# Expert output evacuation split between the scalar and vector engines, with request-major rows and 64-row scatter products

A Trainium2 kernel in raw Bass, reviewed for correctness before it was run.

## The reference

~~~python
import math
import jax, jax.numpy as jnp
from jax import lax
import numpy as np
D_MODEL = 2048
BATCH = 1
SEQ = 256
DEPTH = 1
DEC_BATCH = 1
DEC_SEQ = 256
PAST_LEN = 128
GRID_W = 64
NA_HEADS = 8
NA_HEAD_DIM = 128
NA_WIN_H = 8
NA_WIN_W = 16
MLA_HEADS = 8
Q_LORA = 512
KV_LORA = 512
NOPE_DIM = 128
ROPE_DIM = 64
V_DIM = 128
ROPE_BASE = 10000.0
Q_BLOCK = 128
N_EXPERTS = 16
EC_CAPACITY = 2
EXPERT_FF = 1024
EPS = 1e-6
NA_WIDTH = NA_HEADS * NA_HEAD_DIM
MLA_WIDTH = MLA_HEADS * V_DIM
MIX_WIDTH = NA_WIDTH + MLA_WIDTH
QK_DIM = NOPE_DIM + ROPE_DIM
P_TOTAL = 3 * NA_WIDTH + Q_LORA + KV_LORA + ROPE_DIM
SPLITS = (NA_WIDTH, 2 * NA_WIDTH, 3 * NA_WIDTH, 3 * NA_WIDTH + Q_LORA, 3 * NA_WIDTH + Q_LORA + KV_LORA)
kernel_name = 'hymba_na_mla_expert_choice_encoder'
def rmsnorm(x, g):
    xf = x.astype(jnp.float32)
    y = xf * lax.rsqrt(jnp.mean(xf * xf, axis=-1, keepdims=True) + EPS)
    return (y * g.astype(jnp.float32)).astype(x.dtype)
def rope_tables(S):
    t = jnp.arange(S)
    row = (t // GRID_W).astype(jnp.float32)
    col = (t % GRID_W).astype(jnp.float32)
    nf = ROPE_DIM // 4
    inv = 1.0 / (ROPE_BASE ** (jnp.arange(nf, dtype=jnp.float32) / nf))
    ar = row[:, None] * inv
    ac = col[:, None] * inv
    return (jnp.cos(ar), jnp.sin(ar), jnp.cos(ac), jnp.sin(ac))
def rotate_half(x, cos, sin):
    x1, x2 = jnp.split(x, 2, axis=-1)
    return jnp.concatenate([x1 * cos - x2 * sin, x2 * cos + x1 * sin], axis=-1)
def rope_2d(x, tabs):
    cr, sr, cc, sc = [t.astype(x.dtype) for t in tabs]
    if x.ndim == 4:
        cr, sr, cc, sc = cr[:, None], sr[:, None], cc[:, None], sc[:, None]
    a = ROPE_DIM // 2
    return jnp.concatenate([rotate_half(x[..., :a], cr, sr), rotate_half(x[..., a:], cc, sc)], axis=-1)
def neighbourhood_attention(q, k, v, rpb):
    B, S, H, D = q.shape
    rows = S // GRID_W
    kh = min(NA_WIN_H, rows)
    kw = NA_WIN_W
    qg = q.reshape(B, rows, GRID_W, H, D)
    kg = k.reshape(B, rows, GRID_W, H, D)
    vg = v.reshape(B, rows, GRID_W, H, D)
    cols = np.arange(GRID_W)
    cstart = np.clip(cols - kw // 2, 0, GRID_W - kw)
    cidx = jnp.asarray(cstart[:, None] + np.arange(kw))
    coff = jnp.asarray(cstart[:, None] + np.arange(kw) - cols[:, None] + (NA_WIN_W - 1))
    scale = D ** -0.5
    def row_block(r):
        rs = jnp.clip(r - kh // 2, 0, rows - kh)
        ks = lax.dynamic_slice_in_dim(kg, rs, kh, axis=1)
        vs = lax.dynamic_slice_in_dim(vg, rs, kh, axis=1)
        kwin = ks[:, :, cidx]
        vwin = vs[:, :, cidx]
        qr = lax.dynamic_index_in_dim(qg, r, axis=1, keepdims=False)
        s = jnp.einsum('bchd,bicjhd->bhcij', qr, kwin).astype(jnp.float32) * scale
        roff = rs + jnp.arange(kh) - r + (NA_WIN_H - 1)
        bias = rpb[:, roff[None, :, None], coff[:, None, :]]
        s = s + bias.astype(jnp.float32)[None]
        p = jax.nn.softmax(s.reshape(B, H, GRID_W, kh * kw), axis=-1)
        p = p.reshape(B, H, GRID_W, kh, kw).astype(v.dtype)
        return jnp.einsum('bhcij,bicjhd->bchd', p, vwin)
    o = lax.map(row_block, jnp.arange(rows))
    return o.transpose(1, 0, 2, 3, 4).reshape(B, S, H * D)
def dense_bidirectional_attention(q, k, v):
    B, S, H, _ = q.shape
    nq = S // Q_BLOCK
    scale = QK_DIM ** -0.5
    qb = q.reshape(B, nq, Q_BLOCK, H, QK_DIM).transpose(1, 0, 2, 3, 4)
    def block(qi):
        s = jnp.einsum('bqhd,bkhd->bhqk', qi, k).astype(jnp.float32) * scale
        p = jax.nn.softmax(s, axis=-1).astype(v.dtype)
        return jnp.einsum('bhqk,bkhd->bqhd', p, v)
    o = lax.map(block, qb)
    return o.transpose(1, 0, 2, 3, 4).reshape(B, S, H * V_DIM)
def expert_choice_ffn(h, w_router, w_gate, w_up, w_down):
    N, D = h.shape
    cap = EC_CAPACITY * N // N_EXPERTS
    aff = jax.nn.softmax((h @ w_router).astype(jnp.float32), axis=-1)
    gates, idx = lax.top_k(aff.T, cap)
    xe = h[idx]
    hid = jax.nn.silu(jnp.einsum('ecd,edf->ecf', xe, w_gate)) * jnp.einsum('ecd,edf->ecf', xe, w_up)
    ye = jnp.einsum('ecf,efd->ecd', hid, w_down) * gates[..., None].astype(h.dtype)
    return jnp.zeros_like(h).at[idx.reshape(-1)].add(ye.reshape(-1, D))
def hybrid_layer(x, norm1_g, w_in, na_q_norm, na_k_norm, na_rpb, q_a_norm, w_q_up, kv_a_norm, w_kv_up,
                 mla_qn_norm, mla_qr_norm, mla_kn_norm, mla_kr_norm, na_out_norm, mla_out_norm, w_out,
                 norm2_g, w_router, w_gate, w_up, w_down):
    B, S, D = x.shape
    tabs = rope_tables(S)
    xn = rmsnorm(x, norm1_g)
    proj = xn @ w_in
    q_na, k_na, v_na, q_lat, kv_lat, k_pe = jnp.split(proj, SPLITS, axis=-1)
    q_na = rmsnorm(q_na.reshape(B, S, NA_HEADS, NA_HEAD_DIM), na_q_norm)
    k_na = rmsnorm(k_na.reshape(B, S, NA_HEADS, NA_HEAD_DIM), na_k_norm)
    v_na = v_na.reshape(B, S, NA_HEADS, NA_HEAD_DIM)
    out_na = neighbourhood_attention(q_na, k_na, v_na, na_rpb)
    q = (rmsnorm(q_lat, q_a_norm) @ w_q_up).reshape(B, S, MLA_HEADS, QK_DIM)
    kv = (rmsnorm(kv_lat, kv_a_norm) @ w_kv_up).reshape(B, S, MLA_HEADS, NOPE_DIM + V_DIM)
    q_nope = rmsnorm(q[..., :NOPE_DIM], mla_qn_norm)
    q_pe = rope_2d(rmsnorm(q[..., NOPE_DIM:], mla_qr_norm), tabs)
    k_nope = rmsnorm(kv[..., :NOPE_DIM], mla_kn_norm)
    v_mla = kv[..., NOPE_DIM:]
    k_pe = rope_2d(rmsnorm(k_pe, mla_kr_norm), tabs)
    q_mla = jnp.concatenate([q_nope, q_pe], axis=-1)
    k_mla = jnp.concatenate([k_nope, jnp.broadcast_to(k_pe[:, :, None, :], (B, S, MLA_HEADS, ROPE_DIM))], axis=-1)
    out_mla = dense_bidirectional_attention(q_mla, k_mla, v_mla)
    mixed = jnp.concatenate([rmsnorm(out_na, na_out_norm), rmsnorm(out_mla, mla_out_norm)], axis=-1)
    h = x + mixed @ w_out
    hn = rmsnorm(h, norm2_g).reshape(B * S, D)
    y = expert_choice_ffn(hn, w_router, w_gate, w_up, w_down).reshape(B, S, D)
    return h + y
def setup_inputs(seed: int = 0) -> dict:
    key = jax.random.key(seed)
    ks = jax.random.split(key, 24)
    f32 = jnp.float32
    L = DEPTH
    def nrm(k, shape, fan_in):
        return jax.random.normal(k, shape, f32) * (fan_in ** -0.5)
    def gain(k, shape):
        return 1.0 + 0.05 * jax.random.normal(k, shape, f32)
    return {
        'x_prompt': jax.random.normal(ks[0], (BATCH, SEQ, D_MODEL), f32),
        'x_sample': jax.random.normal(ks[1], (DEC_BATCH, DEC_SEQ, D_MODEL), f32),
        'norm1_g': gain(ks[2], (L, D_MODEL)),
        'w_in': nrm(ks[3], (L, D_MODEL, P_TOTAL), D_MODEL),
        'na_q_norm': gain(ks[4], (L, NA_HEAD_DIM)),
        'na_k_norm': gain(ks[5], (L, NA_HEAD_DIM)),
        'na_rpb': 0.02 * jax.random.normal(ks[6], (L, NA_HEADS, 2 * NA_WIN_H - 1, 2 * NA_WIN_W - 1), f32),
        'q_a_norm': gain(ks[7], (L, Q_LORA)),
        'w_q_up': nrm(ks[8], (L, Q_LORA, MLA_HEADS * QK_DIM), Q_LORA),
        'kv_a_norm': gain(ks[9], (L, KV_LORA)),
        'w_kv_up': nrm(ks[10], (L, KV_LORA, MLA_HEADS * (NOPE_DIM + V_DIM)), KV_LORA),
        'mla_qn_norm': gain(ks[11], (L, NOPE_DIM)),
        'mla_qr_norm': gain(ks[12], (L, ROPE_DIM)),
        'mla_kn_norm': gain(ks[13], (L, NOPE_DIM)),
        'mla_kr_norm': gain(ks[14], (L, ROPE_DIM)),
        'na_out_norm': gain(ks[15], (L, NA_WIDTH)),
        'mla_out_norm': gain(ks[16], (L, MLA_WIDTH)),
        'w_out': nrm(ks[17], (L, MIX_WIDTH, D_MODEL), MIX_WIDTH),
        'norm2_g': gain(ks[18], (L, D_MODEL)),
        'w_router': nrm(ks[19], (L, D_MODEL, N_EXPERTS), D_MODEL),
        'w_gate': nrm(ks[20], (L, N_EXPERTS, D_MODEL, EXPERT_FF), D_MODEL),
        'w_up': nrm(ks[21], (L, N_EXPERTS, D_MODEL, EXPERT_FF), D_MODEL),
        'w_down': nrm(ks[22], (L, N_EXPERTS, EXPERT_FF, D_MODEL), EXPERT_FF),
    }
def reference(x_prompt, x_sample, norm1_g, w_in, na_q_norm, na_k_norm, na_rpb, q_a_norm, w_q_up, kv_a_norm,
              w_kv_up, mla_qn_norm, mla_qr_norm, mla_kn_norm, mla_kr_norm, na_out_norm, mla_out_norm, w_out,
              norm2_g, w_router, w_gate, w_up, w_down):
    hp = x_prompt
    hs = x_sample
    for l in range(DEPTH):
        lp = (norm1_g[l], w_in[l], na_q_norm[l], na_k_norm[l], na_rpb[l], q_a_norm[l], w_q_up[l], kv_a_norm[l],
              w_kv_up[l], mla_qn_norm[l], mla_qr_norm[l], mla_kn_norm[l], mla_kr_norm[l], na_out_norm[l],
              mla_out_norm[l], w_out[l], norm2_g[l], w_router[l], w_gate[l], w_up[l], w_down[l])
        hp = hybrid_layer(hp, *lp)
        hs = hybrid_layer(hs, *lp)
    return (hp, hs)
_drawn_inputs = setup_inputs
def setup_inputs(seed=0):
    import zlib
    import numpy as np
    out = dict(_drawn_inputs(seed))
    spreads = {}
    factors = {'na_rpb': 3.702,
     'mla_qr_norm': 3.684,
     'mla_kr_norm': 3.103,
     'mla_qn_norm': 4.958,
     'mla_kn_norm': 4.629,
     'norm2_g': 2.785}
    for name, (base, spread) in spreads.items():
        noise = np.random.default_rng([zlib.crc32(name.encode()), seed]).standard_normal(out[name].shape)
        drawn = base * np.exp(spread * noise) if base else spread * noise
        out[name] = __import__('jax').numpy.asarray(drawn.astype(out[name].dtype))
    for name, factor in factors.items():
        out[name] = (out[name] * factor).astype(out[name].dtype)
    return out
~~~

## The kernel before

This version passed the check below.

Parts that the change does not touch are left out, as marked.

~~~python
from contextlib import ExitStack
import numpy as np
import concourse.bass as bass
from concourse import mybir
F32 = mybir.dt.float32
F32R = mybir.dt.float32r
ALU = mybir.AluOpType
ACT = mybir.ActivationFunctionType
AX = mybir.AxisListType
P = 128
D = 2048
KD = D // P
NREQ, SEQ = 2, 256
NT = NREQ * SEQ // P
GRID_W, WIN_W, RPB_H, RPB_W = 64, 16, 15, 31
ROWS = SEQ // GRID_W
HEADS = 8
ROPE = 64
NOPE = 128
EXPERTS, FF = 16, 1024
SLOTS = 2 * SEQ // EXPERTS
PAIRS = EXPERTS // 2
EPS = 1e-6
NA_SCALE = float(P) ** -0.5
MLA_SCALE = float(NOPE + ROPE) ** -0.5
OUTSIDE = -1e30
KB = 1024
COLS, _at = {}, 0
for _name, _n in [("ident", P), ("g1", KD), ("g_naq", 1), ("g_nak", 1), ("g_qa", 4), ("g_kva", 4), ("g_qn", 1),
                  ("g_kn", 1), ("g_mix", KD), ("g2", KD), ("wr", KD * 32), ("iota", SLOTS),
                  ("fold64", ROPE), ("fold16", EXPERTS), ("cos", 2 * ROPE), ("sin", 2 * ROPE),
                  ("g_qr", ROPE), ("g_qr_swap", ROPE), ("g_kr", ROPE), ("g_kr_swap", ROPE)]:
    COLS[_name] = (_at, _n)
    _at += _n
NCONST = _at
NFIRST = P + KD
def hybrid_layer(nc, t_in, outs):
# ... lines 38 to 41 left out
    BASE = 16512
# ... lines 43 to 47 left out
    TOP = [M0]
# ... lines 49 to 83 left out
    cut = nc.dram_tensor("rpb_cut", (HEADS, 2 * ROWS - 1, GRID_W, GRID_W), F32, kind="Internal").ap()
    skewed = nc.dram_tensor("rpb_skewed", (HEADS, 2 * ROWS - 1, GRID_W, GRID_W), F32, kind="Internal").ap()
    ring_at = [S0, Q0 + 32 * KB, R0, R0 + 32 * KB, R0 + 48 * KB, R0 + 16 * KB]
    RING = len(ring_at)
    ring = [at(f"ring{i}", [P, 4096], o) for i, o in enumerate(ring_at)]
    y = at("y", [P, NT, D], Q0)
    extra_at = [Q0, Q0 + 16 * KB, X0 + 16 * KB]
    extra = [at(f"extra{i}", [P, 4096], o) for i, o in enumerate(extra_at)]
    AHEAD = RING + len(extra)
    def packed(offset, limit):
        top = [offset]
        def take(name, shape):
            h = at(name, shape, top[0])
            top[0] += -(-4 * int(np.prod(shape[1:])) // 32) * 32
            assert top[0] <= limit, name
            return h
        return take
    ex = packed(X0, X0 + 16 * KB)
    xe = ex("xe", [P, 2, 512])
    xeT = ex("xeT", [P, 2, 4, P])
    hid = ex("hid", [P, 512])
    hidT = ex("hidT", [P, 4, P])
    gT = ex("gT", [P, NREQ, 2, P])
    gate1h = ex("gate1h", [P, NREQ, 2, 2, NREQ, SLOTS])
    ye = at("ye", [P, D], M0)
    ex = packed(M0, M0 + 8 * KB)
    affT = ex("affT", [32, SEQ])
    maskT = ex("maskT", [32, SEQ])
    rankT = ex("rankT", [32, SEQ])
    codeT = ex("codeT", [32, SEQ])
    lgT = ex("lgT", [P, 512])
    onesT = ex("onesT", [32, SEQ])
    top8 = ex("top8", [32, 4, 8])
    logit = ex("logit", [P, NT, EXPERTS])
    elogit = ex("elogit", [P, NT, EXPERTS])
    rmax = ex("rmax", [P, NT])
    hsum = ex("hsum", [P, NT])
    rsumx = ex("rsumx", [P, NT])
    rinv = ex("rinv", [P, NT])
    scratch = small("scratch", [P, 2048])
    p_sb = [at(f"probs{i}", [P, 2, SEQ], M0 + 2 * KB * i) for i in range(2)]
    pT_sb = [at(f"probsT{i}", [P, 2, 2, P], M0 + 4 * KB + 2 * KB * i) for i in range(2)]
    const = small("const", [P, NCONST])
    ms = small("ms", [P, 32])
    sd = small("sd", [P, 32])
# ... lines 129 to 132 left out
    rden = small("rden", [P, 32, 2])
    pick1h = small("pick1h", [P, 2, 2, SLOTS])
    aff = small("aff", [P, 2, 2, EXPERTS])
    code = small("code", [P, 2, 2, EXPERTS])
    hsum_x = small("hsum_x", [P, NT])
    rs_x = small("rs_x", [P, NT])
# ... lines 139 to 143 left out
    with ctx:
        ps = ctx.enter_context(nc.psum_tensor("ps", [P, 8, 512], F32))
        def sem(name):
            return ctx.enter_context(nc.semaphore(name))
# ... lines 148 to 187 left out
        aff_ready = sem("aff_ready")
        affT_done = sem("affT_done")
        codeT_ready = sem("codeT_ready")
        code_done = sem("code_done")
        y_set = sem("y_set")
        ring_landed = [sem(f"ring_landed{i}") for i in range(RING)]
        extra_landed = [sem(f"extra_landed{i}") for i in range(len(extra))]
        piece_used = sem("piece_used")
        pick_ready = sem("pick_ready")
        gate1h_ready = sem("gate1h_ready")
        gathered = sem("gathered")
        xe_act = sem("xe_act")
        xe_dve = sem("xe_dve")
        xeT_done = sem("xeT_done")
        xeT_ready = sem("xeT_ready")
        silu_ready = sem("silu_ready")
        hid_ready = sem("hid_ready")
        hidT_done = sem("hidT_done")
        hidT_ready = sem("hidT_ready")
        gT_done = sem("gT_done")
        gT_ready = sem("gT_ready")
        ye_ready = sem("ye_ready")
        scattered = sem("scattered")
        y_added = sem("y_added")
        out_landed = sem("out_landed")
        def cc(name, i=0, n=None):
            a, k = COLS[name]
            return const[:, a + i:a + i + (k if n is None else n)]
        ident = cc("ident")
        chunks = []
        def chunk(kind, weights, cols, act, nk, **kw):
            chunks.append(dict(kind=kind, w=weights, cols=cols, act=act, nk=nk, **kw))
        w_in_v = w_in.rearrange("(k p) n -> p k n", p=P)
        w_out_v = w_out.rearrange("(k p) n -> p k n", p=P)
        q_up_v = w_q_up.rearrange("(k p) (h d) -> p k h d", p=P, h=HEADS)
        kv_up_v = w_kv_up.rearrange("(k p) (h d) -> p k h d", p=P, h=HEADS)
        for n, (dst, gain) in enumerate([(qT, "g_naq"), (kT, "g_nak")]):
            for c in range(2):
                chunk("norm", w_in_v[:, :, 1024 * n + 512 * c:1024 * n + 512 * c + 512], 512, actT, KD,
                      dst=dst, head=4 * c, gain=gain, gsize=P, stage=stage_s)
        for c in range(2):
            chunk("v", w_in_v[:, :, 2048 + 512 * c:2560 + 512 * c], 512, actT, KD, dst=v_na, at=512 * c)
        NA_AFTER = len(chunks) - 1
# ... lines 231 to 245 left out
        MLA_AFTER = len(chunks) - 1
        for c in range(4):
            chunk("out", w_out_v[:, :, 512 * c:512 * c + 512], 512, None, KD, at=512 * c)
        NCH = len(chunks)
        pieces = []
        for c, ch in enumerate(chunks):
            steps = [ch["nk"]] if ch["cols"] == ROPE else [2, 2, 4, 4, 4] if c == 0 else [4] * (ch["nk"] // 4)
            k = 0
            for n in steps:
                pieces.append(dict(c=c, k0=k, nk=n, first=k == 0, last=k + n == ch["nk"]))
                k += n
        NP = len(pieces)
        chunk_first = {q["c"]: p for p, q in enumerate(pieces) if q["first"]}
        chunk_last = {q["c"]: p for p, q in enumerate(pieces) if q["last"]}
        OUT0 = chunk_first[MLA_AFTER + 1]
        turns = []
        def turn(nb, split, src, dst, gain=None, rows=P):
            turns.append(dict(nb=nb, split=split, src=src, dst=dst, gain=gain, rows=rows, banks=[4, 5, 6, 7]))
            return len(turns) - 1
        def cols_of(buf, b, w=P):
            return lambda t: buf[:, t, w * b:w * b + w]
        for i in range(4):
            turn(4, True, [cols_of(xt, 4 * i + b) for b in range(4)],
                 [(actT[0][:, 4 * i + b, :], actT[1][:, 4 * i + b, :]) for b in range(4)],
                 [cc("g1", 4 * i + b, 1) for b in range(4)])
        posts, slots, last_turn = 0, 0, {}
        for ch in chunks:
# ... lines 273 to 276 left out
            posts += 1
            slots += ch["stage"] is not None
            ch["freed"] = last_turn.get(id(ch["stg"]))
            stg = ch["stg"]
# ... lines 281 to 327 left out
        TURNED = [sum(q["nb"] for q in turns[:i]) for i in range(len(turns) + 1)]
        BY_ACT = [sum(acts_of(q) for q in turns[:i]) for i in range(len(turns) + 1)]
        BY_DVE = [sum(dves_of(q) for q in turns[:i]) for i in range(len(turns) + 1)]
# ... lines 331 to 341 left out
        EVAC_A = [sum(0 if q["kind"] == "out" else 2 for q in chunks[:c]) for c in range(NCH + 1)]
        EVAC_D = [sum(4 if q["kind"] == "out" else 0 if q["cols"] == ROPE else 2 for q in chunks[:c])
                  for c in range(NCH + 1)]
        PLAIN = [sum(not q["last"] for q in pieces[:p]) for p in range(NP + 1)]
# ... lines 346 to 363 left out
        NU = 2 * HEADS
# ... lines 365 to 378 left out
        ROOTS = {k: i + 1 for k, i in norm_index.items()}
        SQ, NORMED = [], []
# ... lines 381 to 386 left out
        RAW_COUNT = []
# ... lines 388 to 405 left out
        def _(sp):
# ... lines 407 to 428 left out
            def load_biases(heads):
                sp.wait_ge(bias_saved, 32)
                for h in heads:
                    b = bias[h % 2]
                    if h >= 2:
                        sp.wait_ge(bias_used, NREQ * (h - 1))
                    for r in range(ROWS):
                        sp.dma_start(b[64 * (r % 2):64 * (r % 2) + 64, r // 2],
# ... lines 437 to 473 left out
            def load_expert(e):
                if isinstance(e, int) and e == 0:
# ... lines 476 to 487 left out
                    for i in range(AHEAD, 12):
                        sp.wait_ge(piece_used, i - AHEAD + 1)
                        load_piece(0, i)
                else:
                    for i in range(12):
                        early = isinstance(e, int) and e * 12 + i < 2 * AHEAD + RING
                        sp.wait_ge(piece_used, e * 12 + (i + 1 - (AHEAD if early else RING)))
                        load_piece(e, i)
            load_expert(0)
# ... lines 497 to 507 left out
        def _(pool):
# ... lines 509 to 536 left out
            for t in range(NT):
                wait_evacuated(pool, NCH - 1, t)
                pool.wait_ge(piece_used, 2 * AHEAD)
                pool.tensor_copy(y[:, t, :], hid_x[:, t, :]).then_inc(y_set, 1)
        @block.scalar
        def _(act):
            def split_hi(p):
# ... lines 544 to 549 left out
                if chunks[q["c"]]["cols"] == ROPE:
                    dst, src = kpe_halves(p)[0], src.rearrange("p (k n) -> p k n", n=ROPE)
                act.activation(dst, src, ACT.Copy).then_inc(hi_ready, 1)
            def evacuate(c):
                ch = chunks[c]
# ... lines 555 to 560 left out
                if ch["cols"] == ROPE:
                    act.wait_ge(acc_done, NT * c + NT)
                    act.activation(ch["stg"][:, :, ROPE:ROPE + P], ps[:, 0, :].rearrange("p (t n) -> p t n", t=NT),
                                   ACT.Copy).then_inc(evac_act, 1)
                    act.wait_ge(folded, 1)
                    for t in range(NT):
                        last = act.activation(ch["stg"][:, t, 0:ROPE], ps[:, 1, ROPE * t:ROPE * t + ROPE], ACT.Copy,
                                              scale=rs_x[:, t:t + 1])
                    last.then_inc(evac_act, 1)
                    return
                for t in range(NT):
# ... lines 572 to 598 left out
            def attend(first, scale, from_psum):
                for s in range(NU + 1):
# ... lines 601 to 609 left out
                    if s >= 1:
# ... lines 611 to 614 left out
                        act.activation(pT_sb[u % 2][:, :, :, :].rearrange("p k q n -> p (k q n)"),
                                       ps[:, (3, 6)[u % 2], :], ACT.Copy).then_inc(pT_ready, 1)
            def square_outputs(o, key, sums):
                act.wait_ge(norm_done, NORMED[norm_index[key] - 1])
# ... lines 619 to 637 left out
            act.wait_ge(const_landed, 16)
            act.activation(sd[:, 0:1], ident[:, 0:1], ACT.Copy)
            split_hi(0)
            take_turn(0)
            square_x(0)
            for p, q in enumerate(pieces):
# ... lines 644 to 649 left out
                for i in within.get(p, []):
                    take_turn(i)
                if q["last"]:
                    evacuate(q["c"])
                for what, i in after.get(p, []):
# ... lines 655 to 662 left out
                if p - 1 in chunk_last.values() and q["c"] > MLA_AFTER + 1:
                    square_h(q["c"] - MLA_AFTER - 2)
                if q["last"] and q["c"] == NA_AFTER:
                    attend(0, 1.0, False)
                    act.wait_ge(out_ready, 2 * NU)
                    act.wait_ge(pv_done, NU)
                    square_outputs(o_na, "na", ssum[1])
                if q["last"] and q["c"] == MLA_AFTER:
                    take_turn(mix_turns[0])
                    attend(NU, MLA_SCALE, True)
# ... lines 673 to 679 left out
            act.wait_ge(router_done, 1)
            act.activation(lgT[0:64, :], ps[0:64, 6, :], ACT.Copy).then_inc(logitT_act, 1)
            act.wait_ge(logit_max, 1)
            act.activation(elogit[:, :, :], logit[:, :, :], ACT.Exp).then_inc(logit_exp, 1)
            def take_gathered(e):
                act.wait_ge(gathered, 2 * e + 1)
                if not (isinstance(e, int) and e == 0):
                    act.wait_ge(xeT_done, 2 * e - 1)
                act.activation(xe[:, 0, :], ps[:, 4, :], ACT.Copy).then_inc(xe_act, 1)
            def expert(k, i, first=False, more=True):
                e = 2 * k + i
                act.wait_ge(piece_used, 12 * e + 8)
                if not first:
                    act.wait_ge(hidT_done, e)
                act.activation(hid[:, :], ps[:, 0, :], ACT.Silu).then_inc(silu_ready, 1)
                if more:
                    take_gathered(e + 1)
                act.wait_ge(hidT_done, e + 1)
                if not first:
                    act.wait_ge(piece_used, 12 * e)
                act.activation(hidT[:, :, :].rearrange("p c n -> p (c n)"), ps[:, 7, :], ACT.Copy)\
                   .then_inc(hidT_ready, 1)
                if not first and i == 0:
                    act.wait_ge(scattered, 8 * k)
                for h in range(2):
                    act.wait_ge(piece_used, 12 * e + 10 + 2 * h)
                    for n in range(2):
                        q = 2 * h + n
                        act.activation(ye[64 * i:64 * i + 64, 512 * q:512 * q + 512], ps[64 * n:64 * n + 64, 2 + h, :],
                                       ACT.Copy).then_inc(ye_ready, 1)
            take_gathered(0)
            expert(0, 0, first=True)
            expert(0, 1)
            with act.Fori(1, PAIRS - 1) as k:
                expert(k, 0)
                expert(k, 1)
            expert(PAIRS - 1, 0)
            expert(PAIRS - 1, 1, more=False)
        @block.vector
        def _(dve):
            order = [0]
            def then(ins):
                order[0] += 1
                ins.then_inc(dve_order, 1)
                dve.wait_ge(dve_order, order[0])
            def split_lo(p):
                q = pieces[p]
                n = q["nk"] * chunks[q["c"]]["cols"]
                dve.wait_ge(hi_ready, p + 1)
                dst, src, hi = (flat(a)[:, 0:n] for a in (w_lo[p % 2], raw[p % 3], w_hi[p % 2]))
                if chunks[q["c"]]["cols"] == ROPE:
                    (hi, dst), src = kpe_halves(p), src.rearrange("p (k n) -> p k n", n=ROPE)
                dve.tensor_tensor(dst, src, hi.bitcast(F32), ALU.subtract).then_inc(lo_ready, 1)
            def evacuate(c):
                ch = chunks[c]
                if ch.get("freed") is not None:
                    dve.wait_ge(turned, TURNED[ch["freed"] + 1])
                if ch["kind"] == "v":
# ... lines 738 to 759 left out
            def rope(ch):
                heads = ch["cols"] // ROPE
                cos, sin = rope_tab[ch["rope"]]
                for t in range(NT):
# ... lines 764 to 768 left out
                    for b in range(2):
                        last = dve.tensor_tensor(t4[:, :, :, b, :], s4[:, :, :, 1 - b, :],
                                          n4[:, :, b, :].unsqueeze(1).to_broadcast([P, heads, 2, 16]), ALU.mult)
                then(last)
                for t in range(NT):
                    v = ch["stg"][:, t, 0:ch["cols"]].rearrange("p (h d) -> p h d", d=ROPE)
                    last = dve.tensor_tensor(v, v, cos[:, t % 2, :].unsqueeze(1).to_broadcast([P, heads, ROPE]),
                                             ALU.mult)
                then(last)
                for t in range(NT):
                    v = ch["stg"][:, t, 0:ch["cols"]]
                    last = dve.tensor_tensor(v, v, scratch[:, 512 * t:512 * t + ch["cols"]], ALU.add)
                last.then_inc(norm_done, 1)
            def norm(c):
                ch = chunks[c]
# ... lines 784 to 851 left out
            for p, q in enumerate(pieces):
# ... lines 853 to 869 left out
                if p == 3:
# ... lines 871 to 876 left out
                    for n, (g, gs) in enumerate([("g_qr", "g_qr_swap"), ("g_kr", "g_kr_swap")]):
                        for j in range(2):
                            dve.tensor_tensor(rope_tab[n][0][:, j, :], cc("cos", ROPE * j, ROPE), cc(g), ALU.mult)
                            last = dve.tensor_tensor(rope_tab[n][1][:, j, :], cc("sin", ROPE * j, ROPE), cc(gs),
                                                     ALU.mult)
                    then(last)
                if q["last"] and q["c"] == NA_AFTER:
                    attend(0, o_na, True)
                    dve.wait_ge(sq_done, SQ[norm_index["na"]])
                    root(ROOTS["na"], ssum[1][:, :], NT, 1024)
                    scale_rows(o_na, 1024)
                if q["last"] and q["c"] == MLA_AFTER:
                    take_turn(mix_turns[0])
                    attend(NU, o_mla, False)
# ... lines 891 to 900 left out
            def per_token(a):
                return a[:, :].unsqueeze(2).to_broadcast([P, NT, EXPERTS])
            then(dve.tensor_tensor(logit[:, :, :], ps[:, 0, 0:NT * EXPERTS].rearrange("p (t e) -> p t e", t=NT),
                                   per_token(rs2), ALU.mult))
            then(dve.tensor_reduce(rmax[:, :], logit[:, :, :], AX.X, ALU.max))
# ... lines 906 to 909 left out
            dve.tensor_tensor(aff[:, :, :, :].rearrange("p j g e -> p g j e"),
                              elogit[:, :, :].rearrange("p (g j) e -> p g j e", g=NREQ),
                              rinv[:, :].rearrange("p (g j) -> p g j", g=NREQ).unsqueeze(3)
                              .to_broadcast([P, NREQ, 2, EXPERTS]), ALU.mult).then_inc(aff_ready, 1)
            then(dve.memset(onesT[:, :], 1.0))
            dve.wait_ge(affT_done, 1)
            left = ps[0:32, 4, 0:SEQ]
            for r in range(SLOTS // 8):
                then(dve.max(top8[:, r, :], left))
                then(dve.match_replace(affT[:, :], top8[:, r, :], left, -1.0))
                left = affT[:, :]
            then(dve.tensor_scalar(maskT[:, :], affT[:, :], 0.0, None, ALU.is_lt))
            then(dve.tensor_tensor_scan(rankT[:, :], onesT[:, :], maskT[:, :], 0.0, ALU.mult, ALU.add))
            dve.tensor_tensor(codeT[:, :], rankT[:, :], maskT[:, :], ALU.mult).then_inc(codeT_ready, 1)
            dve.wait_ge(code_done, 1)
            then(dve.tensor_copy(code[:, :, :, :].rearrange("p j g e -> p (j g e)"), ps[:, 5, 0:64]))
            def pick(e):
                if not (isinstance(e, int) and e == 0):
                    dve.wait_ge(gathered, 2 * e)
                for j in range(2):
                    for g in range(NREQ):
                        last = dve.tensor_scalar(pick1h[:, j, g, :], cc("iota"), code[:, j, g, bass.ds(e, 1)],
                                                 rs2[:, 2 * g + j:2 * g + j + 1], ALU.is_equal, ALU.mult)
                    last.then_inc(pick_ready, 1)
            def gates(k):
                if not (isinstance(k, int) and k == 0):
                    dve.wait_ge(gT_done, k)
                for i in range(2):
                    for g in range(NREQ):
                        for j in range(2):
                            e = bass.ds(2 * k + i, 1)
                            last = dve.tensor_scalar(gate1h[:, g, j, i, g, :], cc("iota"), code[:, j, g, e],
                                                     aff[:, j, g, e], ALU.is_equal, ALU.mult)
                last.then_inc(gate1h_ready, 1)
            def take_gathered(e):
                dve.wait_ge(gathered, 2 * e + 2)
                if not (isinstance(e, int) and e == 0):
                    dve.wait_ge(xeT_done, 2 * e)
                dve.tensor_copy(xe[:, 1, :], ps[:, 5, :]).then_inc(xe_dve, 1)
            def take_xeT(e):
                for b in range(2):
                    dve.wait_ge(xeT_done, 2 * e + b + 1)
                    gain = cc("g2", 8 * b, 8).rearrange("p (n c) -> p c n", n=2).unsqueeze(3)\
                        .to_broadcast([P, 4, 2, 64])
                    dve.tensor_tensor(xeT[:, b, :, :].rearrange("p c (n s) -> p c n s", n=2),
                                      ps[:, b, :].rearrange("p (c n s) -> p c n s", c=4, n=2), gain, ALU.mult)\
                       .then_inc(xeT_ready, 1)
            def add_round(k, r):
                q, j = r // 2, r % 2
                dve.wait_ge(scattered, 8 * k + r + 1)
                v = y[:, j:NT:2, 512 * q:512 * q + 512]
                dve.tensor_tensor(v, v, ps[:, 4 + 2 * j:6 + 2 * j, :], ALU.add).then_inc(y_added, 1)
            def expert(k, i, first=False, more=True):
                e = 2 * k + i
                if more:
                    pick(e + 1)
                if i == 1:
                    gates(k)
                if i == 0 and not first:
                    for r in range(8):
                        add_round(k - 1, r)
                dve.wait_ge(silu_ready, e + 1)
                dve.wait_ge(piece_used, 12 * e + 8)
                dve.tensor_tensor(hid[:, :], hid[:, :], ps[:, 1, :], ALU.mult).then_inc(hid_ready, 1)
                if more:
                    take_gathered(e + 1)
                if i == 1:
                    dve.wait_ge(gT_done, k + 1)
                    dve.tensor_copy(gT[:, :, :, :].rearrange("p g j n -> p (g j n)"), ps[:, 6, :]).then_inc(gT_ready, 1)
                if more:
                    take_xeT(e + 1)
            pick(0)
            take_gathered(0)
            take_xeT(0)
            then(dve.memset(gate1h[:, :, :, :, :, :], 0.0))
            expert(0, 0, first=True)
            expert(0, 1)
            dve.wait_ge(y_set, NT)
            with dve.Fori(1, PAIRS - 1) as k:
                expert(k, 0)
                expert(k, 1)
            expert(PAIRS - 1, 0)
            expert(PAIRS - 1, 1, more=False)
            for r in range(8):
                add_round(PAIRS - 1, r)
        @block.tensor
        def _(pe):
            def piece(p):
                q = pieces[p]
                ch = chunks[q["c"]]
                c, cols = q["c"], ch["cols"]
                i = input_turn(ch, q["k0"], q["nk"])
                if p == chunk_first[1]:
# ... lines 1003 to 1011 left out
                if cols == ROPE:
# ... lines 1013 to 1021 left out
                    for t in range(NT):
                        mm = pe.matmul(ps[:, 1, ROPE * t:ROPE * t + ROPE], ch["stg"][:, t, ROPE:ROPE + P],
                                       cc("fold64"), start=True, stop=True)
                    mm.then_inc(folded, 1)
                    return
# ... lines 1027 to 1031 left out
                for k in range(q["nk"]):
# ... lines 1033 to 1036 left out
                    for t in range(NT):
# ... lines 1038 to 1044 left out
                        if kk == ch["nk"] - 1:
                            mm.then_inc(acc_done, 1)
                if not q["last"]:
                    mm.then_inc(piece_done, 1)
            def last_piece(q, ch, c, hi, lo):
# ... lines 1050 to 1086 left out
            def attend(first, q_of, k_of, v, c):
# ... lines 1088 to 1126 left out
                for s in range(NU + 1):
# ... lines 1128 to 1131 left out
                    if s >= 1:
                        values(first + s - 1)
            wr = cc("wr").rearrange("p (k e) -> p k e", k=KD)
            def router_products(i):
                wait_turned_out(pe, i + 1)
# ... lines 1137 to 1143 left out
            def stay_warm(n):
                for _ in range(n):
                    pe.matmul(ps[:, 1, 0:P], ident, ident, start=True, stop=True)
            pe.wait_ge(const_landed, 16)
            do_turn(0)
            stay_warm(6)
            for p, q in enumerate(pieces):
                piece(p)
                for what, i in after.get(p, []):
                    (do_turn if what == "turn" else router_products)(i)
                if q["last"] and q["c"] == NA_AFTER:
                    wait_turned_out(pe, chunks[NA_AFTER - 2]["turns"][-1] + 1)
                    attend(0, lambda h: [qT[:, h]], lambda h: [kT[:, h]], v_na, q["c"])
                if q["last"] and q["c"] == MLA_AFTER:
                    do_turn(mix_turns[0])
                    attend(NU, lambda h: [qnT[:, h], qpeT[:, h]], lambda h: [knT[:, h], kpeT], v_mla, q["c"])
# ... lines 1160 to 1164 left out
            for t in range(NT):
                mm = pe.matmul(ps[:, 0, EXPERTS * t:EXPERTS * t + EXPERTS], lgT[:, P * t:P * t + P], cc("fold16"),
                               start=True, stop=True)
            mm.then_inc(folded, 1)
            pe.wait_ge(aff_ready, 1)
            for j in range(2):
                mm = pe.transpose(ps[0:32, 4, P * j:P * j + P], aff[:, j, :, :].rearrange("p g e -> p (g e)"), ident)
            mm.then_inc(affT_done, 1)
            stay_warm(13)
            pe.wait_ge(codeT_ready, 1)
            for j in range(2):
                mm = pe.transpose(ps[:, 5, 32 * j:32 * j + 32], codeT[:, P * j:P * j + P], ident[0:32, 0:32])
            mm.then_inc(code_done, 1)
            def gather(e):
                for b in range(2):
                    for j in range(2):
                        if b == 0:
                            pe.wait_ge(pick_ready, 2 * e + j + 1)
                        for n in range(2):
                            for g in range(NREQ):
                                r = 64 * n + 32 * g
                                mm = pe.matmul(ps[r:r + 32, 4 + b, :], pick1h[:, j, g, :],
                                               hid_x[:, 2 * g + j, 512 * (2 * b + n):512 * (2 * b + n) + 512],
                                               start=j == 0, stop=j == 1)
                    mm.then_inc(gathered, 1)
            def turn_xe(e):
                for b in range(2):
                    pe.wait_ge((xe_act, xe_dve)[b], e + 1)
                    for c in range(4):
                        mm = pe.transpose(ps[:, b, P * c:P * c + P], xe[:, b, P * c:P * c + P], ident)
                    mm.then_inc(xeT_done, 1)
            def landed(e, i):
                buf, sem_landed, value = place(e, i)
                pe.wait_ge(sem_landed, value)
                return buf
            def scatter(r):
                q, j = r // 2, r % 2
                for g in range(NREQ):
                    mm = pe.matmul(ps[:, 4 + 2 * j + g, :], gT[:, g, j, :], ye[:, 512 * q:512 * q + 512],
                                   start=True, stop=True)
                mm.then_inc(scattered, 1)
            def down(e, i, first):
                h, a = (i - 8) // 2, i % 2
                w = landed(e, i)[:, :].rearrange("p (k n) -> p k n", n=1024)
                if a == 0 and not first:
                    pe.wait_ge(ye_ready, 4 * e + 2 * h - 2)
                for k in range(4):
                    for n in range(2):
                        mm = pe.matmul(ps[64 * n:64 * n + 64, 2 + h, :], hidT[:, k, 64 * a:64 * a + 64],
                                       w[:, k, 512 * n:512 * n + 512], start=a == 0 and k == 0, stop=a == 1 and k == 3)
                mm.then_inc(piece_used, 1)
            def expert(k, i, first=False, more=True):
                e = 2 * k + i
                for m in range(8):
                    if m in (0, 2):
                        pe.wait_ge(xeT_ready, 2 * e + 1 + m // 2)
                    w = landed(e, m)[:, :].rearrange("p (c n) -> p c n", c=4)
                    b, n = (m % 4) // 2, m % 2
                    for c in range(4):
                        for half in range(2):
                            mm = pe.matmul(ps[64 * half:64 * half + 64, m // 4, :], xeT[:, b, c, 64 * n:64 * n + 64],
                                           w[:, c, 512 * half:512 * half + 512],
                                           start=m % 4 == 0 and c == 0, stop=m % 4 == 3 and c == 3)
                    mm.then_inc(piece_used, 1)
                    if i == 0 and not first:
                        if m == 0:
                            pe.wait_ge(ye_ready, 8 * k)
                            pe.wait_ge(gT_ready, k)
                            pe.wait_ge(hidT_ready, e)
                        if m >= 2:
                            pe.wait_ge(y_added, 8 * k + (m - 9))
                        scatter(m)
                if i == 0 and not first:
                    pe.wait_ge(y_added, 8 * k)
                if more:
                    gather(e + 1)
                if i == 1:
                    pe.wait_ge(gate1h_ready, k + 1)
                    for g in range(NREQ):
                        for j in range(2):
                            mm = pe.transpose(ps[:, 6, P * (2 * g + j):P * (2 * g + j) + P],
                                              gate1h[:, g, j, :, :, :].rearrange("p i r s -> p (i r s)"), ident)
                    mm.then_inc(gT_done, 1)
                pe.wait_ge(hid_ready, e + 1)
                for c in range(4):
                    mm = pe.transpose(ps[:, 7, P * c:P * c + P], hid[:, P * c:P * c + P], ident)
                mm.then_inc(hidT_done, 1)
                if more:
                    turn_xe(e + 1)
                pe.wait_ge(hidT_ready, e + 1)
                for m in range(8, 12):
                    down(e, m, first)
                    if not more and m % 2:
                        last_rounds(m - 9)
                        last_rounds(m - 8)
            def last_rounds(q):
                pe.wait_ge(ye_ready, 4 * (EXPERTS - 1) + q + 1)
                if q == 0:
                    pe.wait_ge(gT_ready, PAIRS)
                for r in (2 * q, 2 * q + 1):
                    if r >= 2:
                        pe.wait_ge(y_added, 8 * (PAIRS - 1) + r - 1)
                    scatter(r)
            gather(0)
            turn_xe(0)
            expert(0, 0, first=True)
            expert(0, 1)
            with pe.Fori(1, PAIRS - 1) as k:
                expert(k, 0)
                expert(k, 1)
            expert(PAIRS - 1, 0)
            expert(PAIRS - 1, 1, more=False)
def constants(inputs):
    row = (np.arange(SEQ) // GRID_W).astype(np.float32)
    col = (np.arange(SEQ) % GRID_W).astype(np.float32)
    nf = ROPE // 4
    inv = (1.0 / (10000.0 ** (np.arange(nf, dtype=np.float32) / nf))).astype(np.float32)
    ar, ac = row[:, None] * inv, col[:, None] * inv
# ... lines 1283 to 1286 left out
    def column(name):
        return np.asarray(inputs[name])[0].reshape(-1, P).T
    def rows(a):
        return np.broadcast_to(a, (P, a.shape[-1]))
    def swapped(a):
        return a.reshape(2, 2, 16)[:, ::-1].reshape(-1)
    qr, kr = np.asarray(inputs["mla_qr_norm"])[0], np.asarray(inputs["mla_kr_norm"])[0]
    wr = np.zeros((P, KD, 32), np.float32)
    wr[:, :, :EXPERTS] = np.asarray(inputs["w_router"])[0].reshape(KD, P, EXPERTS).transpose(1, 0, 2)
    parts = dict(ident=np.eye(P), g1=column("norm1_g"), g_naq=column("na_q_norm"), g_nak=column("na_k_norm"),
                 g_qa=column("q_a_norm"), g_kva=column("kv_a_norm"), g_qn=column("mla_qn_norm"),
                 g_kn=column("mla_kn_norm"),
                 g_mix=np.concatenate([column("na_out_norm"), column("mla_out_norm")], 1), g2=column("norm2_g"),
                 wr=wr.reshape(P, -1), fold64=np.tile(np.eye(ROPE), (2, 1)),
                 fold16=np.tile(np.eye(32)[:, :EXPERTS], (4, 1)),
                 iota=rows(np.arange(1, SLOTS + 1)), cos=tiles(cos), sin=tiles(sin), g_qr=rows(qr),
                 g_qr_swap=rows(swapped(qr)), g_kr=rows(kr), g_kr_swap=rows(swapped(kr)))
    out = np.zeros((P, NCONST), np.float32)
    for name, (a, n) in COLS.items():
        out[:, a:a + n] = parts[name]
    return out
_INS = ["x_prompt", "x_sample", "w_in", "na_rpb", "w_q_up", "w_kv_up", "w_out", "w_gate", "w_up", "w_down"]
def kernel(**inputs):
# ... lines 1310 to 1314 left out
    ins = {n: nc.dram_tensor(n, a.shape, mybir.dt.from_np(a.dtype), kind="ExternalInput").ap()
           for n, a in arrays.items()}
    outs = [nc.dram_tensor(n, (1, SEQ, D), F32, kind="ExternalOutput").ap() for n in ("y_prompt", "y_sample")]
# ... lines 1318 to 1321 left out
~~~

## The change

The change shares the copying of expert outputs from PSUM into `ye` between two engines: the scalar engine takes the 32 rows of the first request and the vector engine the 32 rows of the second, each counted on its own semaphore. The rows of `ye` and of the transposed gate matrix are reordered so that all rows of one request are contiguous. Each scatter product can then contract over only the 64 rows that matter to its request, and the zero blocks are left out.

~~~diff
--- before.py
+++ after.py
@@ -103,9 +103,9 @@
     xeT = ex("xeT", [P, 2, 4, P])
     hid = ex("hid", [P, 512])
     hidT = ex("hidT", [P, 4, P])
     gT = ex("gT", [P, NREQ, 2, P])
-    gate1h = ex("gate1h", [P, NREQ, 2, 2, NREQ, SLOTS])
+    gate1h = ex("gate1h", [P, NREQ, 2, NREQ, 2, SLOTS])
     ye = at("ye", [P, D], M0)
     ex = packed(M0, M0 + 8 * KB)
     affT = ex("affT", [32, SEQ])
     maskT = ex("maskT", [32, SEQ])
@@ -205,9 +205,10 @@
         hidT_done = sem("hidT_done")
         hidT_ready = sem("hidT_ready")
         gT_done = sem("gT_done")
         gT_ready = sem("gT_ready")
-        ye_ready = sem("ye_ready")
+        ye_first = sem("ye_first")
+        ye_second = sem("ye_second")
         scattered = sem("scattered")
         y_added = sem("y_added")
         out_landed = sem("out_landed")
         def cc(name, i=0, n=None):
@@ -704,10 +705,10 @@
                 for h in range(2):
                     act.wait_ge(piece_used, 12 * e + 10 + 2 * h)
                     for n in range(2):
                         q = 2 * h + n
-                        act.activation(ye[64 * i:64 * i + 64, 512 * q:512 * q + 512], ps[64 * n:64 * n + 64, 2 + h, :],
-                                       ACT.Copy).then_inc(ye_ready, 1)
+                        act.activation(ye[32 * i:32 * i + 32, 512 * q:512 * q + 512], ps[64 * n:64 * n + 32, 2 + h, :],
+                                       ACT.Copy).then_inc(ye_first, 1)
             take_gathered(0)
             expert(0, 0, first=True)
             expert(0, 1)
             with act.Fori(1, PAIRS - 1) as k:
@@ -937,9 +938,9 @@
                 for i in range(2):
                     for g in range(NREQ):
                         for j in range(2):
                             e = bass.ds(2 * k + i, 1)
-                            last = dve.tensor_scalar(gate1h[:, g, j, i, g, :], cc("iota"), code[:, j, g, e],
+                            last = dve.tensor_scalar(gate1h[:, g, j, g, i, :], cc("iota"), code[:, j, g, e],
                                                      aff[:, j, g, e], ALU.is_equal, ALU.mult)
                 last.then_inc(gate1h_ready, 1)
             def take_gathered(e):
                 dve.wait_ge(gathered, 2 * e + 2)
@@ -977,8 +978,18 @@
                     dve.wait_ge(gT_done, k + 1)
                     dve.tensor_copy(gT[:, :, :, :].rearrange("p g j n -> p (g j n)"), ps[:, 6, :]).then_inc(gT_ready, 1)
                 if more:
                     take_xeT(e + 1)
+                take_second(e, i, first)
+            def take_second(e, i, first):
+                if not first and i == 0:
+                    dve.wait_ge(scattered, 4 * e)
+                for h in range(2):
+                    dve.wait_ge(piece_used, 12 * e + 10 + 2 * h)
+                    for n in range(2):
+                        q = 2 * h + n
+                        dve.tensor_copy(ye[64 + 32 * i:96 + 32 * i, 512 * q:512 * q + 512],
+                                        ps[64 * n + 32:64 * n + 64, 2 + h, :]).then_inc(ye_second, 1)
             pick(0)
             take_gathered(0)
             take_xeT(0)
             then(dve.memset(gate1h[:, :, :, :, :, :], 0.0))
@@ -1199,16 +1210,18 @@
                 return buf
             def scatter(r):
                 q, j = r // 2, r % 2
                 for g in range(NREQ):
-                    mm = pe.matmul(ps[:, 4 + 2 * j + g, :], gT[:, g, j, :], ye[:, 512 * q:512 * q + 512],
+                    rows = slice(64 * g, 64 * g + 64)
+                    mm = pe.matmul(ps[:, 4 + 2 * j + g, :], gT[rows, g, j, :], ye[rows, 512 * q:512 * q + 512],
                                    start=True, stop=True)
                 mm.then_inc(scattered, 1)
             def down(e, i, first):
                 h, a = (i - 8) // 2, i % 2
                 w = landed(e, i)[:, :].rearrange("p (k n) -> p k n", n=1024)
                 if a == 0 and not first:
-                    pe.wait_ge(ye_ready, 4 * e + 2 * h - 2)
+                    pe.wait_ge(ye_first, 4 * e + 2 * h - 2)
+                    pe.wait_ge(ye_second, 4 * e + 2 * h - 2)
                 for k in range(4):
                     for n in range(2):
                         mm = pe.matmul(ps[64 * n:64 * n + 64, 2 + h, :], hidT[:, k, 64 * a:64 * a + 64],
                                        w[:, k, 512 * n:512 * n + 512], start=a == 0 and k == 0, stop=a == 1 and k == 3)
@@ -1227,9 +1240,10 @@
                                            start=m % 4 == 0 and c == 0, stop=m % 4 == 3 and c == 3)
                     mm.then_inc(piece_used, 1)
                     if i == 0 and not first:
                         if m == 0:
-                            pe.wait_ge(ye_ready, 8 * k)
+                            pe.wait_ge(ye_first, 8 * k)
+                            pe.wait_ge(ye_second, 8 * k)
                             pe.wait_ge(gT_ready, k)
                             pe.wait_ge(hidT_ready, e)
                         if m >= 2:
                             pe.wait_ge(y_added, 8 * k + (m - 9))
@@ -1242,9 +1256,9 @@
                     pe.wait_ge(gate1h_ready, k + 1)
                     for g in range(NREQ):
                         for j in range(2):
                             mm = pe.transpose(ps[:, 6, P * (2 * g + j):P * (2 * g + j) + P],
-                                              gate1h[:, g, j, :, :, :].rearrange("p i r s -> p (i r s)"), ident)
+                                              gate1h[:, g, j, :, :, :].rearrange("p r i s -> p (r i s)"), ident)
                     mm.then_inc(gT_done, 1)
                 pe.wait_ge(hid_ready, e + 1)
                 for c in range(4):
                     mm = pe.transpose(ps[:, 7, P * c:P * c + P], hid[:, P * c:P * c + P], ident)
@@ -1257,9 +1271,10 @@
                     if not more and m % 2:
                         last_rounds(m - 9)
                         last_rounds(m - 8)
             def last_rounds(q):
-                pe.wait_ge(ye_ready, 4 * (EXPERTS - 1) + q + 1)
+                pe.wait_ge(ye_first, 4 * (EXPERTS - 1) + q + 1)
+                pe.wait_ge(ye_second, 4 * (EXPERTS - 1) + q + 1)
                 if q == 0:
                     pe.wait_ge(gT_ready, PAIRS)
                 for r in (2 * q, 2 * q + 1):
                     if r >= 2:
~~~

## The check

The check is the build for the chip, then a run in the instruction-level simulator with its race detector on. The run must end, and the outputs must be finite and agree with the reference within bounds. The ways it can end:

A. it passes
B. a data race: two accesses to the same memory (SBUF, PSUM or DRAM) that nothing orders, a PSUM bank conflict among them
C. a semaphore race: a wait that different increments can meet, or an increment or clear that is not ordered with a wait and can change what the wait sees
D. deadlock or hang: instructions wait on each other for ever, whether the build finds the cycle, the simulator stops, or the run times out
E. NaN or inf turns up in an output or on the way
F. wrong values: finite, but they differ from the reference by more than the check allows
G. a read of memory that was never written or still holds another tile's data, or an access out of bounds
H. the build refuses the kernel: no space, an operand or instruction that the hardware rules do not allow, or a check of the builder such as low-precision accumulation
I. the chip stops the program with an error

## The review, before the run

**Layout.** `down` leaves row 64n + 32g + s in bank 2+h. ACT copies `ps[64 * n:64 * n + 32, 2 + h, :]` to `ye[32 * i:32 * i + 32, ...]`. DVE copies `ps[64 * n + 32:64 * n + 64, ...]` to `ye[64 + 32 * i:96 + 32 * i, ...]`. So `ye` row = 64g + 32i + s.

`gate1h[:, g, j, g, i, :]`, flattened by `"p r i s -> p (r i s)"`, puts request g in the same rows 64g + 32i + s. Contracting `gT[rows, g, j, :]` with `ye[rows, ...]` is right, and the dropped rows were zero. All 128 rows of `ye` are written before a pair is scattered.

**Operand rules.** All start partitions are 0, 32, 64 or 96. The matmul operands both start at 64g with 64 rows. The two row tiles write different banks, 4+2j and 5+2j. The DVE copy has one PSUM input and no SBUF tensor input.

**PSUM banks 2 and 3.** ACT reads quadrants 0 and 2, DVE reads 1 and 3. The Trainium skill's PSUM page states that collisions are per bank and quadrant, so concurrent reads are legal. A stricter per-bank checker would be a small risk. PE rewrites bank 2+h only after `ye_first` and `ye_second` reach 4e+2h-2, which is both copies of that bank for expert e-1. Safe.

**`ye` reuse.** For i == 0, DVE waits `scattered >= 4 * e` = 8k, the same bound ACT uses. The older tenants of M0 are finished through the `affT_done`, `code_done` and `piece_used` chain.

**Steady loop.** `take_second(e)` sits at the end of DVE's `expert` and waits for `piece_used` 12e+10 and 12e+12. PE reaches both in expert e after `hid_ready` and `hidT_ready`, which do not depend on `take_second(e)`. The scatters of a pair run in the next pair's i = 0 expert, by which time DVE has left `take_second` and runs `add_round`. No cycle for e = 0 to 14.

**The tail, least trusted.** The last expert, e = 15, with `more=False`, interleaves scatters with its down products:

- PE runs `down` for m = 8 and 9, so `piece_used` = 190.
- At m = 9, `if not more and m % 2` calls `last_rounds(0)` and `last_rounds(1)`.
- `last_rounds(0)` waits for 61 on both `ye` semaphores. DVE's h = 0 pass waits for 190 and gives 62, so scatters 0 and 1 go.
- `last_rounds(1)` waits for 62, then at r = 2 executes `pe.wait_ge(y_added, 8 * (PAIRS - 1) + r - 1)`, that is 57.

Pairs 0 to 6 supply 56 increments of `y_added`. The 57th is `add_round(7, 0)`, which DVE issues only in `for r in range(8): add_round(PAIRS - 1, r)`, after `expert(PAIRS - 1, 1, more=False)` returns.

That call now ends in `take_second(15, 1, False)`. Its h = 1 pass executes `dve.wait_ge(piece_used, 12 * e + 10 + 2 * h)`, which is 180 + 12 = 192. Increments 191 and 192 come from `down` for m = 10 and 11, which PE issues after `last_rounds(1)`.

PE therefore holds at `y_added >= 57` with `piece_used` at 190, while DVE holds at `piece_used >= 192` with `y_added` at 56. Both streams are in order. ACT also waits for 192 and cannot help; no other engine in the shown code raises either semaphore. In the old version ACT alone waited for 192, and DVE was free to run the add rounds.

**Semaphore totals.** Each `ye` semaphore gets 4 per expert, 64 in all, which matches every wait. No increment is missing; the order of waits inside DVE's stream is what closes the cycle. Numerics are unchanged in kind.

Chances: A 3%, B 4%, C 1%, D 87%, E 0.5%, F 1%, G 0.5%, H 2.5%, I 0.5%.

Forecast: D

## The result

The version deadlocked.

~~~text
DeadlockException: Deadlock detected!
simulate(): machine quiescent with 33 timeline(s) still parked — deadlock:
  core 0 I-1450: parked on SemWait { wait: SyncWait { sync_type: semaphore, id: 163, ant_name: Some("piece_used"), wait_mode: sem_ge_imm, wait_value: Some(192), wait_reg: None }, receive_overhead_ns: 8 }
  core 0 I-1451: parked on DeviceAcquire { device: Engine { engine: Activation, component: WAIT_STAGE }, role: OTHER, parts: DeviceParts { mask: 65535, mode: 0 } }
  core 0 I-2719: parked on SemWait { wait: SyncWait { sync_type: semaphore, id: 163, ant_name: Some("piece_used"), wait_mode: sem_ge_imm, wait_value: Some(192), wait_reg: None }, receive_overhead_ns: 7 }
  core 0 I-2720: parked on DeviceAcquire { device: Engine { engine: DVE, component: WAIT_STAGE }, role: OTHER, parts: DeviceParts { mask: 65535, mode: 0 } }
  core 0 I-2722: parked on DeviceAcquire { device: Engine { engine: DVE, component: WAIT_STAGE }, role: OTHER, parts: DeviceParts { mask: 65535, mode: 0 } }
  core 0 I-2724: parked on DeviceAcquire { device: Engine { engine: DVE, component: WAIT_STAGE }, role: OTHER, parts: DeviceParts { mask: 65535, mode: 0 } }
  core 0 I-2726: parked on DeviceAcquire { device: Engine { engine: DVE, component: WAIT_STAGE }, role: OTHER, parts: DeviceParts { mask: 65535, mode: 0 } }
  core 0 I-2728: parked on DeviceAcquire { device: Engine { engine: DVE, component: WAIT_STAGE }, role: OTHER, parts: DeviceParts { mask: 65535, mode: 0 } }
  core 0 I-2730: parked on DeviceAcquire { device: Engine { engine: DVE, component: WAIT_STAGE }, role: OTHER, parts: DeviceParts { mask: 65535, mode: 0 } }
  core 0 I-2732: parked on DeviceAcquire { device: Engine { engine: DVE, component: WAIT_STAGE }, role: OTHER, parts: DeviceParts { mask: 65535, mode: 0 } }
  core 0 I-2734: parked on DeviceAcquire { device: Engine { engine: DVE, component: WAIT_STAGE }, role: OTHER, parts: DeviceParts { mask: 65535, mode: 0 } }
  core 0 I-465: parked on SemWait { wait: SyncWait { sync_type: semaphore, id: 180, ant_name: Some("y_added"), wait_mode: sem_ge_imm, wait_value: Some(57), wait_reg: None }, receive_overhead_ns: 0 }
  core 0 I-7753: parked on DeviceAcquire { device: Engine { engine: PE, component: WAIT_STAGE }, role: OTHER, parts: DeviceParts { mask: 65535, mode: 0 } }
  core 0 I-7753: parked on SemWait { wait: SyncWait { sync_type: semaphore, id: 180, ant_name: Some("y_added"), wait_mode: sem_ge_imm, wait_value: Some(57), wait_reg: None }, receive_overhead_ns: 29 }
[cut]
~~~

## The repair

A later version passed the same check. Against the failing version:

~~~diff
--- before.py
+++ after.py
@@ -973,42 +973,43 @@
                 dve.wait_ge(piece_used, 12 * e + 8)
                 dve.tensor_tensor(hid[:, :], hid[:, :], ps[:, 1, :], ALU.mult).then_inc(hid_ready, 1)
                 if more:
                     take_gathered(e + 1)
                 if i == 1:
                     dve.wait_ge(gT_done, k + 1)
                     dve.tensor_copy(gT[:, :, :, :].rearrange("p g j n -> p (g j n)"), ps[:, 6, :]).then_inc(gT_ready, 1)
                 if more:
                     take_xeT(e + 1)
-                take_second(e, i, first)
-            def take_second(e, i, first):
                 if not first and i == 0:
                     dve.wait_ge(scattered, 4 * e)
                 for h in range(2):
-                    dve.wait_ge(piece_used, 12 * e + 10 + 2 * h)
-                    for n in range(2):
-                        q = 2 * h + n
-                        dve.tensor_copy(ye[64 + 32 * i:96 + 32 * i, 512 * q:512 * q + 512],
-                                        ps[64 * n + 32:64 * n + 64, 2 + h, :]).then_inc(ye_second, 1)
+                    take_second(e, i, h)
+                    if not more:
+                        for r in range(4 * h, 4 * h + 4):
+                            add_round(PAIRS - 1, r)
+            def take_second(e, i, h):
+                dve.wait_ge(piece_used, 12 * e + 10 + 2 * h)
+                for n in range(2):
+                    q = 2 * h + n
+                    dve.tensor_copy(ye[64 + 32 * i:96 + 32 * i, 512 * q:512 * q + 512],
+                                    ps[64 * n + 32:64 * n + 64, 2 + h, :]).then_inc(ye_second, 1)
             pick(0)
             take_gathered(0)
             take_xeT(0)
             then(dve.memset(gate1h[:, :, :, :, :, :], 0.0))
             expert(0, 0, first=True)
             expert(0, 1)
             dve.wait_ge(y_set, NT)
             with dve.Fori(1, PAIRS - 1) as k:
                 expert(k, 0)
                 expert(k, 1)
             expert(PAIRS - 1, 0)
             expert(PAIRS - 1, 1, more=False)
-            for r in range(8):
-                add_round(PAIRS - 1, r)
         @block.tensor
         def _(pe):
             def piece(p):
                 q = pieces[p]
                 ch = chunks[q["c"]]
                 c, cols = q["c"], ch["cols"]
                 i = input_turn(ch, q["k0"], q["nk"])
                 if p == chunk_first[1]:
                     pe.wait_ge(gains_landed, 16)
~~~

## Which parts matter

Each of these was run through the same check:

- only the part of the repair at lines 982 to 983 (from `take_second(e, i, first)`) of the failing version: deadlocked, as before
- only the part of the repair at lines 987 to 991 (from `dve.wait_ge(piece_used, 12 * e + 10 + 2 * h)`) of the failing version: deadlocked, as before
- only the part of the repair at lines 1004 to 1005 (from `for r in range(8):`) of the failing version: deadlocked, as before
- the repair without its part at lines 982 to 983 (from `take_second(e, i, first)`) of the failing version: deadlocked, as before
- the repair without its part at lines 987 to 991 (from `dve.wait_ge(piece_used, 12 * e + 10 + 2 * h)`) of the failing version: deadlocked, as before
- the repair without its part at lines 1004 to 1005 (from `for r in range(8):`) of the failing version: failed with a data race ("RaceCondition: Single-core race (core 0) / WRITE(y_97) without proper synchronization with prior op READ(y_97) that updates out_landed to 16, but this WRITE only waited on out_landed >= 0. The prior op is SDMA packets on HWDGE queue of SP (qSPDynamicHW) engines 0,1,2,3,4,5,6,7,8,9,10,11,12,13,14,15 (#320 on engine 0). / Prior Instruction I-465 :  SP DMACopy wait:S[y_added]>=57 out=[dt.float32@y_prompt_set:[[2048, 128], [1, 512]]] in=[dt.float32@y_97_set:[[8192, 128], [1, 512]]] queue=qSPDynamicHW mode=Copy oob_is_err=True cce_op=AluOpType.bypass single_p")

## Why

**The fault.** DVE's `take_second(e, i, first)` makes both evacuation passes of an expert before it returns. The change calls it at the end of `expert`. In the last expert (e = 15) that puts DVE's wait for the last down products ahead of its last eight `add_round` calls. PE needs the first two of those calls before it issues the last down products.

**Code order on PE, e = 15.**
1. `down` for m = 8 and 9 brings `piece_used` to 12 × 15 + 10 = 190.
2. `if not more and m % 2:` calls `last_rounds(0)`, which issues scatters 0 and 1 without a `y_added` wait, then `last_rounds(1)`.
3. At r = 2, `pe.wait_ge(y_added, 8 * (PAIRS - 1) + r - 1)` asks for 56 + 2 - 1 = 57. PE stops here.
4. `down` for m = 10 and 11, which would make `piece_used` 191 and 192, comes later.

**Code order on DVE.**
1. The rounds of pairs 0 to 6 have given `y_added` = 56.
2. In `take_second`, h = 0 waits for 190 and copies, so `ye_second` reaches 62.
3. h = 1 runs `dve.wait_ge(piece_used, 12 * e + 10 + 2 * h)`, that is 192. DVE stops here.
4. `add_round(PAIRS - 1, 0)`, the 57th increment, stands after `expert(PAIRS - 1, 1, more=False)` returns.

Each engine waits for something the other issues later. The message shows both values: I-7753 (PE) on `y_added` 57 and I-2719 on `piece_used` 192, with DVE instructions queued behind it. ACT's I-1450, also on 192, and SP's output copy I-465, on 57, wait on the cycle without being part of it. ACT waited for 192 in the passing version too.

**The repair.** The lines that break the cycle are the ones after `take_second(e, i, h)`: under `if not more:`, `add_round` runs for r = 4h to 4h+3. Rounds 0 to 3 now precede the wait for 192. Rounds 0 and 1 bring `y_added` to 57 and 58, which release scatters 2 and 3, and PE then reaches `down` for m = 10 and 11. This cures the ordering; no wait is weakened.

**What the runs of parts decide.** All three parts were needed.
- Lines 982 to 983 fold the body into `expert`, where `more` is in scope. Alone they leave DVE's order as it was, and that run deadlocked.
- Lines 987 to 991 without that folding deadlocked, with or without the third part. By reading, `expert` then passes `first` where the new helper expects `h`, so one half per expert is copied. Where those runs stalled is not printed.
- Lines 1004 to 1005 only delete the old trailing loop. Deleted without the new rounds, nothing makes the 57th increment, and that run deadlocked.
- With the first two parts and the old loop kept, the deadlock is gone. The rounds run a second time, and a write of `y` races with SP's output copy.

**Not concerned.** The new `gate1h` order, the 64-row scatter products, the two `ye` semaphores and the quadrant split of banks 2 and 3 are unchanged in the repaired version, which passed.

**Not settled.** Putting the last `down` products ahead of `last_rounds(1)` on PE might also break the cycle; not run.

## On a chip

Yes, the kernel would hang and the run would time out: the cycle is in the semaphore waits of the code. The Trainium skill's PSUM page says the VectorE queue is strict FIFO and matmuls complete in program order, and its page on debugging hangs names unsatisfiable semaphore waits as a usual cause. No chip run is shown.

## The review in hindsight

The forecast of D was right, and the review named the cycle the tool reported, down to the values 57 and 192.

The deciding step was to leave the steady loop, where no cycle exists, and lay out the peeled last expert separately. There `last_rounds` puts scatters between the down products. The review then placed the 57th `y_added` increment after DVE's `expert` call returns, and increments 191 and 192 of `piece_used` after PE's `last_rounds(1)`. Totals alone would have missed it, since the review also found that no increment is missing.

It correctly set ACT aside as another waiter on 192. It did not mention SP's output copy, also parked on 57; that copy only waits on the cycle. Its judgement that the quadrant split and the new row layout were safe is borne out by the repaired version, which keeps both.

## What to carry to other kernels

When work moves to another engine, list everything that engine does later in its stream and ask which other engine needs that work before it can release the new wait. Enough increments in total do not rule out a deadlock: here the missing 57th increment existed, but it stood behind the new wait. Trace the peeled first and last trips on their own, because a tail that interleaves stages can have different dependencies from the steady loop. When late work is moved earlier, delete it from its old place: the run that kept the old loop traded the deadlock for a data race.
